# A change to a kernel

A Trainium2 kernel in raw Bass. Each change is traced through the code before it is run; then its result is given, and at the end why.

## The inputs

From the reference program:

~~~python
D_MODEL = 1024
BATCH = 1
SEQ = 512
DEPTH = 1
MOBA_HEADS = 8
MOBA_HEAD_DIM = 64
MOBA_BLOCK = 256
MOBA_TOPK = 3
MOBA_Q_CHUNK = 16
MOBA_WIDTH = MOBA_HEADS * MOBA_HEAD_DIM
DIFF_HEADS = 4
DIFF_HEAD_DIM = 64
DIFF_Q_BLOCK = 128
DIFF_WIDTH = DIFF_HEADS * 2 * DIFF_HEAD_DIM
N_BRANCHES = 2
IN_COLS = 3 * MOBA_WIDTH + 3 * DIFF_WIDTH + N_BRANCHES * D_MODEL
D_FF = -(-8 * D_MODEL // (3 * 256)) * 256
NORM_EPS = 1e-6
SUBLN_EPS = 1e-5
ALIBI_MAX_BIAS = 8.0
NEG = -1e30
GLA_HEADS = 4
GLA_DK = 64
GLA_DV = 128
GLA_GATE_RANK = 16
GLA_GATE_TAU = 16.0
GLA_CHUNK = 64
GLA_QK = GLA_HEADS * GLA_DK
GLA_V = GLA_HEADS * GLA_DV
ATTN_HEADS = 8
ATTN_HEAD_DIM = 64
ATTN_DIM = ATTN_HEADS * ATTN_HEAD_DIM
DILATED_PAIRS = ((128, 1), (512, 4), (2048, 16))
ATTN_BLOCK = 128
MIX_WIDTH = GLA_V + ATTN_DIM
IN_SPLITS = (GLA_QK, GLA_QK, GLA_V, GLA_V, GLA_GATE_RANK, ATTN_DIM, ATTN_DIM, ATTN_DIM)
IN_WIDTH = sum(IN_SPLITS)
D_FF_2 = 2816
CONV_WIDTH = 3
N_MOD = 6
EPS = 1e-6
def setup_inputs(seed=0):
    out = dict(first_inputs(seed))
    for name, value in second_inputs(seed + 1).items():
        if name != "x":
            out[name + "_2"] = value
    return out
def setup_inputs(seed=0):
    import zlib
    import numpy as np
    out = dict(_drawn_inputs(seed))
    spreads = {}
    factors = {'lam_q1': 29.962,
     'b_ada_2': 3.995,
     'norm1_g_2': 8.0,
     'gla_w_gate_2': 2.951,
     'gla_b_gate_2': 40.913,
     'gla_norm_g_2': 8.0,
     'q_norm_g_2': 8.0,
     'k_norm_g_2': 8.0,
     'norm2_g_2': 8.0,
     'conv_b_2': 8.0}
    for name, (base, spread) in spreads.items():
        noise = np.random.default_rng([zlib.crc32(name.encode()), seed]).standard_normal(out[name].shape)
        drawn = base * np.exp(spread * noise) if base else spread * noise
        out[name] = __import__('jax').numpy.asarray(drawn.astype(out[name].dtype))
    for name, factor in factors.items():
        out[name] = (out[name] * factor).astype(out[name].dtype)
    return out
~~~

## The kernel

This version passes the check below. Parts that the changes do not touch are left out, as marked.

~~~python
from contextlib import ExitStack, contextmanager
import numpy as np
import concourse.bass as bass
from concourse import mybir
F32 = mybir.dt.float32
F32R = mybir.dt.float32r
I32 = mybir.dt.int32
ACT = mybir.ActivationFunctionType
ALU = mybir.AluOpType
P = 128
S = 512
NT = S // P
D = 1024
KD = D // P
FF = 2816
NF = FF // P
SLOTS = 3
KU = 8
# ... lines 19 to 50 left out
ROUNDS = [(10, "qkgg", 0), (14, "qkgg", 4), (18, "qkgg", 8), (22, "qkgg", 12),
# ... lines 52 to 54 left out
OUTPUTS = [(first + t, half) for first, kinds, _ in ROUNDS for t, kind in enumerate(kinds)
# ... lines 56 to 64 left out
def output_of(i, t, half=0):
# ... lines 66 to 70 left out
class Waits:
    def __init__(self, eng):
        self.eng, self.n, self.loop = eng, {}, None
    def next(self, signal, ahead=0, times=1):
        unit, credit = signals[signal.name]
        key = (signal.name, ahead)
        self.n[key] = self.n.get(key, 0) + times
        value = self.n[key] - ahead + credit
        if self.loop is None:
            assert value > 0, f"below 1: {key}"
            return value * unit
        i, per, start = self.loop
        assert key in per, f"not in the loop: {key}"
        assert start[key] + times - ahead + credit > 0, f"starts below 1: {key}"
        return i * (per[key] * unit) + value * unit
    def skip(self, signal, times, ahead=0):
        key = (signal.name, ahead)
        self.n[key] = self.n.get(key, 0) + times
    def start(self, units, phase):
        for s in range(SLOTS):
            self.n[(units[s].name, 0)] = UNITS_BEFORE[phase][s]
# ... lines 92 to 105 left out
def build(nc, a, out):
    with ExitStack() as ctx:
# ... lines 108 to 120 left out
        def signal(name, unit=1, credit=0):
            sem = ctx.enter_context(nc.semaphore(name))
            signals[sem.name] = (unit, credit)
            return sem
        ident = sb("ident", [P])
        ones = sb("ones", [P])
# ... lines 127 to 137 left out
        modc = sb("modc", [48])
        mod_a = sb("mod_a", [2, 8])
        ada_sum = sb("ada_sum", [2, 2])
        eps6 = sb("eps6", [1])
# ... lines 142 to 150 left out
        xT = sb("xT", [KD, S])
        raw = sb("raw", [SLOTS, KU, P])
        w_hi = sb("w_hi", [SLOTS, KU, P], F32R)
        w_lo = sb("w_lo", [SLOTS, KU, P], F32R)
        h_at = base[0]
        h_hi = sb("h_hi", [KD, S], F32R)
        h_lo = sb("h_lo", [KD, S], F32R)
        (oT,), _ = region(h_at, ("oT", [KD, S], F32))
        tmp_at = base[0]
        hbuf = sb("hbuf", [2, S])
        sq = sb("sq", [2, S])
        sqacc = sb("sqacc", [S])
        rstd = sb("rstd", [S])
# ... lines 164 to 166 left out
        (y_hi, y_lo), work_at = region(big_at, ("y_hi", [KD, S], F32R), ("y_lo", [KD, S], F32R))
# ... lines 168 to 201 left out
        (glr, wgate, gstate, gss, grs, gbl, mi, mj, mx), small_end = region(
            big_at + 8192, ("glr", [S], F32), ("wgate", [256], F32), ("gstate", [2, 2, P], F32),
            ("gss", [2, 4], F32), ("grs", [2, 4], F32), ("gbl", [2, NCH], F32),
            ("mi", [P], I32), ("mj", [P], I32), ("mx", [P], F32))
# ... lines 206 to 210 left out
        bank = [ctx.enter_context(nc.psum_tensor(f"bank{i}", [P, S], F32)) for i in range(8)]
        G0, G1, S0, S1, T0, T1, O0, O1 = bank
# ... lines 213 to 236 left out
        split_ready = [signal(f"split_ready{s}", credit=1) for s in range(SLOTS)]
        unit_done = [signal(f"unit_done{s}", credit=1) for s in range(SLOTS)]
        ms_ready = signal("ms_ready")
        rstd_ready = signal("rstd_ready")
# ... lines 241 to 243 left out
        xr_ready = signal("xr_ready")
        n_hi = signal("n_hi")
        h_ready = signal("h_ready", credit=2)
# ... lines 247 to 263 left out
        drained_x = [signal("drained_x0", credit=1), signal("drained_x1", credit=1)]
        sq_g = [signal("sq_g0"), signal("sq_g1")]
        sq_used = [signal("sq_used0", credit=1), signal("sq_used1", credit=1)]
# ... lines 267 to 288 left out
        gv_turned = signal("gv_turned")
        gv_evac = signal("gv_evac")
        kb_turned, kb_evac = signal("kb_turned"), signal("kb_evac")
        gres_r = signal("gres_r")
        go_done = signal("go_done")
        gs_done = signal("gs_done")
        gs_ready = signal("gs_ready")
        gn_ready = signal("gn_ready")
        gon_ready = signal("gon_ready")
# ... lines 298 to 303 stand in the diff
            eng.wait_ge(unit_done[n % SLOTS], n // SLOTS + 2)
        def output_done(eng, u):
            n, half = OUTPUTS[u]
            if half:
                tile_done(eng, n)
            else:
                eng.wait_ge(half_done, HALVED.index(n) + 1)
        def dilated_bank(p, s):
            return O0 if (p, s) == (0, 2) else G[(3 * p + s) % 2]
        def wait_dilated_bank(eng, p, s):
            p, s = divmod(3 * p + s - 2, 3)
            eng.wait_ge((q_staged, k_staged, v_staged)[s], p + 1)
        def w_out_bank(t):
            return (G0, G1, O1, T0, T1)[t % 5]
# ... lines 318 to 330 left out
        def _(pool):
            w = Waits(pool)
            step = signal("pool_step")
            def then(ins):
                ins.then_inc(step, 1)
                pool.wait_ge(step, w.next(step))
# ... lines 337 to 343 left out
            pool.memset(sqacc[:, :], 0.0).then_inc(step, 1)
            pool.wait_ge(step, w.next(step))
            pool.drain().then_inc(const_ready, 1)
            for k in range(KD):
                pool.wait_ge(sq_g[k % 2], w.next(sq_g[k % 2]))
                pool.tensor_tensor(sqacc[:, :], sqacc[:, :], sq[:, k % 2, :], ALU.add).then_inc(sq_used[k % 2], 1)
                pool.wait_ge(sq_used[k % 2], w.next(sq_used[k % 2]))
# ... lines 351 to 360 left out
            with w.repeat(48, {(ada_used[0], 1): 1, (ada_used[1], 1): 1}) as t:
                for half in range(2):
                    pool.wait_ge(ada_used[half], w.next(ada_used[half], ahead=1))
                    pool.dma_start(ada[:, half, :], a["w_ada"][bass.ds(t, 1), :, half * S:half * S + S]
                                   .rearrange("t p k -> (t p) k")).then_inc(ada_in[half], 16)
# ... lines 366 to 370 left out
        def _(sp):
# ... lines 372 to 431 left out
            for g in range(2):
                w.skip(drained_x[g], 4)
            for k in range(KD):
                sp.wait_ge(drained_x[k % 2], w.next(drained_x[k % 2]))
                sp.dma_start(out[:, k, :], xT[:, k, :]).then_inc(stored, 16)
            sp.wait_ge(stored, 16 * KD)
        @block.tensor
        def _(pe):
            w = Waits(pe)
            for free in unit_done:
                pe.sem_inc(free, 1)
            def products(to, slot, hi, lo, k0=0, k1=KU, rhs0=0, K=KU, first=0, fresh=None, late=None, ready=None):
                if k0 == 0 and not ready:
                    pe.wait_ge(split_ready[slot], w.next(split_ready[slot]))
                for k in range(k0, k1):
                    if fresh:
                        pe.wait_ge(fresh, w.next(fresh))
                    if late and k == k1 - 1:
                        pe.wait_ge(late, w.next(late))
                    for n, (wt, act_) in enumerate(((w_hi, hi), (w_hi, lo), (w_lo, hi))):
                        last = pe.matmul(to[:, :], wt[:, slot, k, :], act_[:, rhs0 + k, :],
                                         start=(k == first and n == 0), stop=(k == K - 1 and n == 2))
                return last
            def unit(to, slot, hi, lo, k0=0, k1=KU, rows=None, **kw):
                if rows:
                    (k0, k_), (k_, k1) = rows
                    products(to, slot, hi, lo, k0, k_, ready=half_lo, **kw)
                    pe.wait_ge(split_ready[slot], w.next(split_ready[slot]))
                    k0 = k_
# ... lines 461 to 466 stand in the diff
                pe.wait_ge(sq_used[0], w.next(sq_used[0], times=4))
                pe.matmul(S0[:, :], ones[:, :], sqacc[:, :], start=True, stop=False)
                pe.wait_ge(sq_g[1], w.next(sq_g[1], times=4))
                pe.matmul(S0[:, :], ones[:, :], sq[:, 1, :], start=False, stop=True).then_inc(ms_ready, 1)
            def sum_squares_by_tile():
                for k in range(KD):
                    pe.wait_ge(sq_g[k % 2], w.next(sq_g[k % 2]))
                    pe.matmul(S0[:, :], ones[:, :], sq[:, k % 2, :], start=(k == 0),
                              stop=(k == KD - 1)).then_inc(sq_used[k % 2] if k < KD - 1 else ms_ready, 1)
                for g in range(2):
                    w.skip(sq_used[g], 4)
            def two_units(to, slots):
                for slot in slots:
                    pe.wait_ge(split_ready[slot], w.next(split_ready[slot]))
                for k in range(KU):
                    pe.wait_ge(h_ready, w.next(h_ready))
                    for g, slot in enumerate(slots):
                        for n, (wt, act_) in enumerate(((w_hi, h_hi), (w_hi, h_lo), (w_lo, h_hi))):
                            last = pe.matmul(to[g][:, :], wt[:, slot, k, :], act_[:, k, :],
                                             start=(k == 0 and n == 0), stop=(k == KU - 1 and n == 2))
                        if k == KU - 1:
                            last.then_inc(unit_done[slot], 1)
# ... lines 489 to 494 left out
            def qk_norm_sums(m):
                pe.wait_ge((q_staged, k_staged)[m], 1)
                pe.wait_ge(qk_rs[0], 1) if m else None
                pe.matmul(S1[:, :], blk[:, :], qk_sq[:, m, :], start=True, stop=True).then_inc(qk_ms, 1)
            def value_products(n, banks):
                slot = n % SLOTS
                pe.wait_ge(split_ready[slot], w.next(split_ready[slot]))
# ... lines 502 to 512 left out
                last.then_inc(unit_done[slot], 1)
            def turn_rstd():
                pe.wait_ge(rstd_ready, 1)
# ... lines 516 to 521 left out
            for g in range(2):
                w.skip(sq_g[g], 4)
                pe.wait_ge(sq_used[g], w.next(sq_used[g], times=4))
            pe.matmul(T1[:, :], ones[:, :], sqacc[:, :], start=True, stop=True).then_inc(ms_ready, 1)
# ... lines 526 to 533 left out
            def step(i, n):
                first, kinds, _ = ROUNDS[i]
                t, k = divmod(n, KU)
                slot = (first + t) % SLOTS
                if k == 0:
                    pe.wait_ge(split_ready[slot], w.next(split_ready[slot]))
                half = k // 4 if kinds[t] == "a" else 0
# ... lines 541 to 545 left out
                hi, lo = (y_hi, y_lo) if kinds[t] == "a" else (h_hi, h_lo)
# ... lines 547 to 608 left out
            for i in range(8):
                steps = KU * len(ROUNDS[i][1])
# ... lines 611 to 642 left out
            def branch_row(n, half, k):
                slot = n % SLOTS
# ... lines 645 to 650 left out
                if k == 3:
                    last.then_inc(unit_done[slot] if half else half_done, 1)
            for n in range(44, 48):
                pe.wait_ge(split_ready[n % SLOTS], w.next(split_ready[n % SLOTS]))
                late = 3 if n == 44 else 4
                for half in range(2):
                    for k in range(late):
                        branch_row(n, half, k)
                if n == 44:
                    pe.wait_ge(yb_ready, 8)
                    for half in range(2):
                        branch_row(n, half, 3)
            def two_tiles(hi, lo, read, times, fresh=None):
                def pair(fresh=None):
                    for s in range(2):
                        pe.wait_ge(read[s], w.next(read[s], ahead=1))
                        unit(G[s], s, hi, lo, fresh=None if s else fresh)
                if fresh:
                    pair(fresh)
                with w.repeat(times, {**{split_ready[s]: 1 for s in range(2)}, (read[0], 1): 1, (read[1], 1): 1}):
                    pair()
            def ffn(read0, read1, squares):
                def up():
                    pe.wait_ge(read1, w.next(read1, ahead=1))
                    unit(G1, 1, h_hi, h_lo)
# ... lines 676 to 685 stand in the diff
                gate()
                with w.repeat(NF - 2, {**{split_ready[s]: 1 for s in range(2)}, (read0, 1): 1, (read1, 1): 1}):
                    up()
                    gate()
            def down(read):
                pe.wait_ge(f_ready, w.next(f_ready, times=NF - 1))
                def pair(late=None):
                    for g in range(2):
                        pe.wait_ge(read[g], w.next(read[g], ahead=1))
                        unit(OB[g], 1, f_hi, f_lo, rhs0=8, K=NF)
                        unit(OB[g], 0, f_hi, f_lo, K=NF, first=-1)
                        products(OB[g], 2, f_hi, f_lo, 0, 6, rhs0=16, K=6, first=-1,
                                 late=None if g else late).then_inc(unit_done[2], 1)
                pair(f_ready)
                with w.repeat(3, {**{split_ready[s]: 2 for s in range(3)}, (read[0], 1): 1, (read[1], 1): 1}):
# ... lines 701 to 703 left out
            two_tiles(m_hi, m_lo, drained, 3, fresh=mix_ready)
# ... lines 705 to 716 left out
            for n in range(1, 12):
# ... lines 718 to 720 left out
                if n >= 5 and n < 9:
                    h = n - 5
                    pe.wait_ge(gv_staged, w.next(gv_staged))
                    if h == 0:
                        pe.wait_ge(z_copied, w.next(z_copied, times=2))
# ... lines 726 to 730 left out
                if n >= 4:
                    lv = n - 4
                    pe.wait_ge(lev_ready, w.next(lev_ready))
                    for h in range(4):
                        half = slice(64 * (h % 2), 64 * (h % 2) + 64)
# ... lines 736 to 743 left out
            pe.wait_ge(g_evac, w.next(g_evac, times=2))
            project(0, 3)
            pe.wait_ge(gv_evac, w.next(gv_evac, times=2))
            pe.wait_ge(lev_read, w.next(lev_read, times=4))
# ... lines 748 to 790 left out
            def dilated_step(i, n):
# ... lines 792 to 798 left out
                if n == 0:
                    pe.wait_ge(gy_ready, w.next(gy_ready, times=4))
# ... lines 801 to 821 left out
            for i in range(8, 12):
                steps = 24 if i < 11 else 21
# ... lines 824 to 836 left out
                if i == 8:
                    pe.wait_ge(gy_f32, w.next(gy_f32, times=2))
# ... lines 839 to 851 left out
                if i < 11:
                    dilated_fill(i, turn2, steps)
                else:
                    dilated_fill(i, turn2, OWN_VALUES)
                    pair_values(i)
                    dilated_fill(i, OWN_VALUES, steps)
            pe.wait_ge(yb_ready, 12)
            for t in range(KD):
                if t < 3:
                    unit(w_out_bank(t), t, y_hi, y_lo, 7, 8)
                elif t == 3:
                    pe.wait_ge(half_lo, 1)
                    unit(w_out_bank(t), 0, y_hi, y_lo, rows=((0, 4), (4, 8)))
# ... lines 865 to 874 stand in the diff
        def _(act):
            w = Waits(act)
            for s in (silu_r, drained[0], drained[1]):
                act.sem_inc(s, 1)
            def then(ins):
                ins.then_inc(act_step, 1)
                act.wait_ge(act_step, w.next(act_step))
            def split_hi(s, K=KU, by_halves=False):
                act.wait_ge(raw_in[s], w.next(raw_in[s]))
                act.wait_ge(unit_done[s], w.next(unit_done[s], ahead=1))
                k0 = 0
                if by_halves:
                    k0 = K // 2
                    act.activation(w_hi[:, s, 0:k0, :], raw[:, s, 0:k0, :], ACT.Copy).then_inc(half_hi, 1)
                act.activation(w_hi[:, s, k0:K, :], raw[:, s, k0:K, :], ACT.Copy).then_inc(hi_ready[s], 1)
            def square(k, src):
                act.wait_ge(sq_used[k % 2], w.next(sq_used[k % 2], ahead=1))
                act.activation(sq[:, k % 2, :], src, ACT.Square).then_inc(sq_g[k % 2], 1)
            def inverse_rms(buffered=True, sums=S0):
                act.wait_ge(ms_ready, w.next(ms_ready))
                if buffered:
# ... lines 896 to 901 stand in the diff
                    then(act.activation(hbuf[:, k % 2, :], hbuf[:, k % 2, :], ACT.Identity, scale=gain(k), bias=shift(k)))
                    act.activation(h_hi[:, k, :], hbuf[:, k % 2, :], ACT.Copy).then_inc(n_hi, 1)
            def scaled_hi(k):
                act.activation(y_hi[:, k, :], xT[:, k, :], ACT.Identity, scale=col("norm_mix_pre_g", k)).then_inc(xg_hi, 1)
            def normed_hi(k):
                act.wait_ge(n_f32, w.next(n_f32))
                act.activation(h_hi[:, k, :], hbuf[:, k % 2, :], ACT.Copy).then_inc(n_hi, 1)
            act.preload_act_table_set("natural_log_exp_and_others")
            act.wait_ge(vec_in, w.next(vec_in))
# ... lines 911 to 924 left out
            act.activation(lams[:, 2:4], lams[:, 0:2], ACT.Exp).then_inc(lam_exp, 1)
# ... lines 926 to 933 left out
            for r, from_ in enumerate((S0, S1, O0, O1)):
                act.activation(v_moba[:, r, :], from_[:, :], ACT.Identity, scale=rcol[:, r:r + 1]).then_inc(v_moba_ready, 1)
# ... lines 936 to 943 left out
            act.activation(qk[:, 0, 0, :], O0[:, :], ACT.Identity, scale=qscale[:, 0:1]).then_inc(qk_ready, 1)
            split_hi(2)
            tile_done(act, 9)
            act.activation(qk[:, 0, 1, :], O1[:, :], ACT.Copy).then_inc(qk_ready, 1)
            def exps(i, r):
                p = ROWOFF[r]
                probs_ = probs if i < 8 else probs_dil
                for m in range(2):
                    act.wait_ge(sc_read, 8 * i + 2 * r + m + 1)
                    act.activation(probs_[:, m, p:p + P * (r + 1)], probs_[:, m, p:p + P * (r + 1)], ACT.Exp, scale=-1.0,
                                   bias=negmaxs[:, r, m:m + 1], accum_out=rowsums[:, r, m:m + 1]).then_inc(e_ready, 1)
            def scale_other(i, r):
# ... lines 956 to 958 left out
                act.activation(p, p, ACT.Identity, scale=by).then_inc(w_other, 1)
            def store_turned(i, n):
                act.wait_ge(w_turned, 3 * i + n + 1)
                to, from_, sem = (((pT_moba if i < 4 else pT_dil)[:, 1, :, :], T1, turned1) if two_maps(i) else
                                  (pT_diff, T0, turned0))
                if n == 0:
                    act.activation(to[:, 0, 0:2 * P], from_[:, 0:2 * P], ACT.Copy)
                    act.activation(to[:, 1, P:2 * P], from_[:, 2 * P:3 * P], ACT.Copy).then_inc(sem, 1)
# ... lines 967 to 970 left out
            def store_output(i, t):
# ... lines 972 to 978 left out
                if kind == "q":
                    act.activation(qk[:, (i + 1) % 2, 0, :], bank_[:, :], ACT.Identity,
                                   scale=qscale[:, i + 1:i + 2]).then_inc(free, 1)
                elif kind == "k":
                    act.activation(qk[:, (i + 1) % 2, 1, :], bank_[:, :], ACT.Copy).then_inc(free, 1)
                else:
                    to = gate_to(i, t)
# ... lines 986 to 1080 left out
            def x_tile(g, c):
                act.wait_ge(drained_x[g], w.next(drained_x[g]))
                square(g, xT[:, c, :])
# ... lines 1084 to 1162 left out
            for n in range(12):
# ... lines 1164 to 1181 left out
                if n == 0:
                    act.wait_ge(z_done, w.next(z_done))
                    for t in range(2):
                        z, l = zs[t]
                        act.activation(z[:, :], TB[t][:, :], ACT.Identity, bias=col("gla_b_gate_2", t)).then_inc(z_copied, 1)
                    act.wait_ge(z_copied, w.next(z_copied, times=2))
                    for t in range(2):
# ... lines 1189 to 1191 left out
                        act.activation(l[:, :], l[:, :], ACT.Ln, bias=ones[:, 0:1]).then_inc(z_ln, 1)
                if n >= 4:
                    level_exp(n - 3)
            act.activation(qb[:, :, :], gb[:, :, :], ACT.Exp, scale=1.0 / GLA_TAU).then_inc(dec_exp, 1)
            act.activation(gbl[:, :, :], gb[:, :, P - 1:S:P], ACT.Exp, scale=1.0 / GLA_TAU).then_inc(dec_exp, 1)
            act.wait_ge(g_evac, w.next(g_evac, times=13))
            act.activation(gres[:, :, :], gres[:, :, :], ACT.Silu).then_inc(gres_r, 1)
            act.preload_act_table_set("natural_log_exp_and_others")
            def chunk_hi(c):
                act.wait_ge(gy_f32, w.next(gy_f32))
                act.activation(y_hi[:, 0:4, P * c:P * c + P], gyf[:, :].rearrange("p (h q) -> p h q", q=P),
                               ACT.Copy).then_inc(gy_hi, 1)
            for c in range(NCH):
# ... lines 1205 to 1210 left out
                act.activation(grs[:, c % 2, :], grs[:, c % 2, :], ACT.Exp, scale=-0.5).then_inc(gn_ready, 1)
# ... lines 1212 to 1242 left out
                scale_other(i, 3)
                store_turned(i, 1)
                if i < 11:
                    stage_k(p + 1)
                    split_hi(1)
                    qk_inverse_rms(p + 1, 1)
                store_turned(i, 2)
            pair_hi(11)
# ... lines 1251 to 1261 stand in the diff
            act.preload_act_table_set("silu_and_others")
            def conv_round(j, gate, up, done, free):
                act.wait_ge(unit_done[done], w.next(unit_done[done]))
                conv_tap(j + NF, up, cval, conv_v)
                if done == 1:
                    split_hi(1)
                act.wait_ge(unit_done[0], w.next(unit_done[0]))
                conv_tap(j, gate, cgate, conv_g)
# ... lines 1270 to 1273 left out
                act.activation(f_hi[:, bass.ds(j, 1), :].rearrange("p a s -> p (a s)"), fbuf[:, :], ACT.Copy).then_inc(f_hi_r, 1)
            conv_round(0, T0, T1, 2, conv_first)
            with w.repeat(NF - 1, {**two, unit_done[0]: 1, unit_done[1]: 1, conv_gd: 1, f_f32: 1}) as j:
                conv_round(j + 1, G0, G1, 1, conv_gd)
            split_hi(2, K=6)
# ... lines 1279 to 1282 left out
        def _(dve):
            w = Waits(dve)
            for free in (*sq_used, f_f32, conv_gd, conv_vd, *drained_x, *ada_used, gate_read, up_read,
                         f_ready, *split_ready, gy_ready):
                dve.sem_inc(free, 1)
            for free in (h_ready, x_ready):
                dve.sem_inc(free, 2)
            dve.sem_inc(lev_read, 4)
            def then(ins):
                ins.then_inc(dve_step, 1)
                dve.wait_ge(dve_step, w.next(dve_step))
            def at_k(t, k):
                return t[:, bass.ds(k, 1), :].rearrange("p a s -> p (a s)")
            def split_lo(s, K=KU, by_halves=False):
                k0 = 0
                if by_halves:
                    k0 = K // 2
                    dve.wait_ge(half_hi, 1)
                    dve.tensor_tensor(w_lo[:, s, 0:k0, :], raw[:, s, 0:k0, :], w_hi[:, s, 0:k0, :].bitcast(F32),
                                      ALU.subtract).then_inc(half_lo, 1)
                dve.wait_ge(hi_ready[s], w.next(hi_ready[s]))
                dve.tensor_tensor(w_lo[:, s, k0:K, :], raw[:, s, k0:K, :], w_hi[:, s, k0:K, :].bitcast(F32),
                                  ALU.subtract).then_inc(split_ready[s], 1)
            def skip_squares():
                for g in range(2):
                    w.skip(sq_g[g], 4)
                    w.skip(sq_used[g], 4)
            def skip_last_square():
                w.skip(sq_g[1], 1)
                w.skip(sq_used[1], 1)
            def add_squares(k):
                dve.wait_ge(sq_g[k % 2], w.next(sq_g[k % 2]))
                dve.tensor_tensor(sqacc[:, :], sqacc[:, :], sq[:, k % 2, :], ALU.add).then_inc(sq_used[k % 2], 1)
                dve.wait_ge(sq_used[k % 2], w.next(sq_used[k % 2]))
            def modulated_lo():
                dve.wait_ge(rstd_ready, w.next(rstd_ready))
                def lo(k):
                    dve.wait_ge(n_hi, w.next(n_hi))
                    dve.tensor_tensor(h_lo[:, k, :], hbuf[:, k % 2, :], h_hi[:, k, :].bitcast(F32),
                                      ALU.subtract).then_inc(h_ready, 1)
                for k in range(KD):
                    dve.wait_ge(h_ready, w.next(h_ready, ahead=2))
                    dve.tensor_tensor(hbuf[:, k % 2, :], xT[:, k, :], rstd[:, :], ALU.mult).then_inc(xr_ready, 1)
# ... lines 1326 to 1331 stand in the diff
                dve.wait_ge(rstd_ready, w.next(rstd_ready))
                def lo(k):
                    dve.wait_ge(n_hi, w.next(n_hi))
                    dve.scalar_tensor_tensor(out=h_lo[:, k, :], in0=xT[:, k, :], scalar=then_scaled(k),
                                             in1=h_hi[:, k, :].bitcast(F32), op0=ALU.mult, op1=ALU.subtract).then_inc(h_ready, 1)
                def scaled(k):
                    dve.wait_ge(x_ready, w.next(x_ready, ahead=2))
                    dve.scalar_tensor_tensor(out=hbuf[:, k % 2, :], in0=from_[:, k, :], scalar=gain(k),
                                             in1=rstd[:, :], op0=ALU.mult, op1=ALU.mult).then_inc(dve_step, 1)
                scaled(0)
                for k in range(KD):
# ... lines 1343 to 1345 left out
                    dve.tensor_tensor(xT[:, k, :], xT[:, k, :], hbuf[:, k % 2, :], ALU.add).then_inc(x_ready, 1)
                    if then_scaled and k >= 1:
                        lo(k - 1)
# ... lines 1349 to 1353 left out
            def scaled_lo(k):
                dve.wait_ge(xg_hi, k + 1)
                dve.scalar_tensor_tensor(out=y_lo[:, k, :], in0=xT[:, k, :], scalar=col("norm_mix_pre_g", k),
                                         in1=y_hi[:, k, :].bitcast(F32), op0=ALU.mult, op1=ALU.subtract).then_inc(xg_ready, 1)
            def normed(k):
                dve.wait_ge(h_ready, w.next(h_ready, ahead=2))
                dve.scalar_tensor_tensor(out=hbuf[:, k % 2, :], in0=xT[:, k, :], scalar=col("norm_mix_pre_g", k),
                                         in1=rstd[:, :], op0=ALU.mult, op1=ALU.mult).then_inc(n_f32, 1)
            def normed_lo(k):
                dve.wait_ge(n_hi, w.next(n_hi))
                dve.tensor_tensor(h_lo[:, k, :], hbuf[:, k % 2, :], h_hi[:, k, :].bitcast(F32),
                                  ALU.subtract).then_inc(h_ready, 1)
# ... lines 1366 to 1382 left out
            dve.tensor_copy(rcol[:, :], T0[:, 0:NT]).then_inc(rcol_ready, 1)
            split_lo(2)
            dve.wait_ge(rstd_ready, w.next(rstd_ready))
# ... lines 1386 to 1443 left out
            def store_turned(i, n):
                if not two_maps(i):
                    return
                to = pT_moba if i < 4 else pT_dil
# ... lines 1448 to 1588 left out
            def modulation(t, parity):
                for half in range(2):
                    dve.wait_ge(ada_in[half], w.next(ada_in[half]))
                    dve.tensor_tensor_reduce(ada[:, half, :], ada[:, half, :], cond[:, half * S:half * S + S], 1.0, 0.0,
                                             ALU.mult, ALU.add, ada_sum[:, parity, half:half + 1]).then_inc(ada_used[half], 1)
                for half in range(2):
                    dve.wait_ge(ada_used[half], w.next(ada_used[half]))
                dve.tensor_tensor(modc[:, bass.ds(t, 1)], ada_sum[:, parity, 0:1], ada_sum[:, parity, 1:2],
                                  ALU.add).then_inc(mod_sum[parity], 1)
            def gated_row(j, second=False):
# ... lines 1599 to 1601 left out
                else:
                    dve.tensor_tensor(cval[:, :], G1[:, :], rstd[:, :], ALU.mult).then_inc(up_read, 1)
# ... lines 1604 to 1607 left out
                dve.tensor_tensor(cgate[:, :], G0[:, :], rstd[:, :], ALU.mult).then_inc(gate_read, 1)
# ... lines 1609 to 1612 left out
                dve.wait_ge(f_ready, w.next(f_ready, ahead=1))
# ... lines 1614 to 1621 left out
            def down(each, more, last=None, follows=False, seventh=None):
# ... lines 1623 to 1629 left out
                for g in range(2):
                    for s in DOWN:
# ... lines 1632 to 1636 left out
                        if g == 0 or follows and s < 2:
                            split_lo(s, K=(6 if s == 2 else KU))
            clear_sum()
            split_lo(2, K=6)
# ... lines 1641 to 1645 left out
                modulation(46, 0)
                modulation(47, 1)
            down(square_and_modulation, {**sums, ada_in[0]: 2, ada_in[1]: 2, ada_used[0]: 2, ada_used[1]: 2}, skip_last_square, follows=True,
                 seventh=last_squares_and_modulation)
            for parity in range(2):
                dve.wait_ge(mod_sum[parity], 24)
            then(dve.tensor_tensor(modc[:, :], modc[:, :], cols[:, VEC_AT["b_ada_2"]:VEC_AT["b_ada_2"] + 48], ALU.add))
            for n, name in enumerate(("norm1_g_2", "norm2_g_2")):
                then(dve.tensor_scalar(mod_a[:, n, :], modc[:, 24 * n + 8:24 * n + 16], 1.0, None, ALU.add))
# ... lines 1655 to 1663 stand in the diff
            then(dve.tensor_tensor(mj[:, :], mi[:, :], mj[:, :], ALU.is_gt))
            for n, h in enumerate(LEVELS):
                then(dve.tensor_scalar(gon[:, 0:P], mx[:, :], float(h), None, ALU.is_ge))
                then(dve.tensor_scalar(gon[:, P:2 * P], mx[:, :], float(2 * h), None, ALU.is_lt))
                then(dve.tensor_tensor(gon[:, 0:P], gon[:, 0:P], gon[:, P:2 * P], ALU.mult))
                then(dve.tensor_tensor(masks[:, n + 1, :], gon[:, 0:P], mj[:, :], ALU.mult))
            then(dve.tensor_scalar(masks[:, 0, :], mx[:, :], 0.0, None, ALU.is_equal))
            for n in (2, 3, 4):
                split_lo(gla_slot(n))
            zs = ((gz, gl), (gvs, gyf))
            for t in range(2):
                z, l = zs[t]
                dve.wait_ge(z_ln, w.next(z_ln))
                then(dve.scalar_tensor_tensor(out=l[:, :], in0=z[:, :], scalar=0.0, in1=l[:, :], op0=ALU.min, op1=ALU.subtract))
                for c in range(NCH):
                    last = dve.tensor_tensor_scan(gb[:, t, P * c:P * c + P], ones[:, :], l[:, P * c:P * c + P], 0.0,
                                                  ALU.mult, ALU.add)
                last.then_inc(b_ready, 1)
            dve.wait_ge(b_ready, w.next(b_ready, times=2))
# ... lines 1683 to 1685 left out
            def level_arg(n):
                e = lev[:, n % 2, :, :]
                if n == 8:
                    b4 = gb[:, :, :].rearrange("p t (c s) -> p (t c) s", s=P)
                    dve.tensor_tensor(e.rearrange("p t (c s) -> p (t c) s", s=P), b4[:, :, P - 1:P].broadcast_to([P, 2 * NCH, P]),
                                      b4, ALU.subtract).then_inc(lev_arg, 1)
# ... lines 1692 to 1696 left out
                dve.tensor_tensor(e1, b1, ref, ALU.subtract).then_inc(lev_arg, 1)
# ... lines 1698 to 1709 left out
            def level_pick(n):
                for h in range(4):
                    dve.wait_ge(lev_read, w.next(lev_read, ahead=4))
                    dve.wait_ge(lev_done, w.next(lev_done))
                    dve.copy_predicated(gacc[:, h, :].rearrange("p (c s) -> p c s", s=P),
                                        masks[:, n:n + 1, :].broadcast_to([P, NCH, P]),
                                        (S0, S1, O0, O1)[h][:, :].rearrange("p (c s) -> p c s", s=P)).then_inc(lev_read, 1)
            dve.wait_ge(g_evac, w.next(g_evac, times=5))
            dve.sem_inc(lev_ready, 1)
# ... lines 1719 to 1763 left out
            for c in range(NCH):
                if c < NCH - 1:
                    dve.wait_ge(gs_done, w.next(gs_done))
                    for h in range(4):
                        t, half = h // 2, slice(64 * (h % 2), 64 * (h % 2) + 64)
# ... lines 1769 to 1824 left out
                store_turned(i, 2)
            pair_lo(11)
            clear_sum()
            def add_to_x(mod, s, banks):
                def each(g, c):
                    dve.wait_ge(unit_done[g if s is None else s], w.next(unit_done[g if s is None else s]))
                    dve.scalar_tensor_tensor(out=at_k(xT, c), in0=banks[g][:, :], scalar=modc[:, bass.ds(c + mod, 1)],
                                             in1=at_k(xT, c), op0=ALU.mult, op1=ALU.add).then_inc(drained_x[g], 1)
                return each
# ... lines 1834 to 1847 stand in the diff
                                              in1=to[:, 2:S], op0=ALU.mult, op1=ALU.add))
                dve.scalar_tensor_tensor(out=to[:, 1:S], in0=bank_[:, 0:S - 1], scalar=col("conv_w_2", t + 2 * NF),
                                         in1=to[:, 1:S], op0=ALU.mult, op1=ALU.add).then_inc(done, 1)
            def conv_gated(j, gate, up, free0, free1):
                conv_taps(j + NF, up, cval, conv_v, free1)
                if free1 is conv_vd:
                    split_lo(1)
                conv_taps(j, gate, cgate, conv_g, free0)
                split_lo(0)
                dve.wait_ge(silu_r, w.next(silu_r))
                dve.wait_ge(free1, w.next(free1))
                dve.wait_ge(f_ready, w.next(f_ready, ahead=1))
                finish_f(j)
            conv_gated(0, T0, T1, conv_first, conv_up)
            with w.repeat(NF - 1, {**two, conv_g: 1, conv_v: 1, dve_step: 2, silu_r: 1, conv_vd: 1, f_f32: 1, f_hi_r: 1, (f_ready, 1): 1}) as j:
                conv_gated(j + 1, G0, G1, conv_gd, conv_vd)
            split_lo(2, K=6)
# ... lines 1865 to 1869 left out
def kernel(**inputs):
# ... lines 1871 to 1892 left out
    parts = []
# ... lines 1894 to 1901 left out
    parts += [np.tile(slopes, (P, 1)).astype(np.float32), by_half.astype(np.float32), by_slope.astype(np.float32)]
# ... lines 1903 to 1914 left out
~~~

## The check

Each version is built for the chip and then run in the instruction-level simulator with its race detector on. The run must end, and the outputs must be finite and agree with the reference within bounds. A version can fail by a data race, a semaphore race, a deadlock, NaN or inf, wrong values, a read of memory that it has not written, or a refusal by the build. The simulator fills memory that was never written with NaN and refuses most reads of bytes that still belong to an earlier tile.

## Change 1, to the kernel above

~~~diff
--- before.py
+++ after.py
@@ -298,6 +298,9 @@
         gy_done = signal("gy_done")
         gy_f32, gy_hi, gy_ready = signal("gy_f32"), signal("gy_hi"), signal("gy_ready", credit=1)
         stored = signal("stored", 16)
+        half_out, half_sq, half_x = signal("half_out"), signal("half_sq"), signal("half_x")
+        TOKENS = (slice(0, S // 2), slice(S // 2, S))
+        SUMS = (S0, O0)
         def col(name, k=0):
             return cols[:, bass.ds(k + VEC_AT[name], 1)]
         def tile_done(eng, n):
@@ -461,6 +464,51 @@
                 last = products(to, slot, hi, lo, k0, k1, **kw)
                 if k1 == KU:
                     last.then_inc(unit_done[slot], 1)
+            def sum_of_half(h):
+                signal_ = sq_g[1] if h else half_sq
+                pe.wait_ge(signal_, w.next(signal_, times=4 if h else 1))
+                pe.matmul(SUMS[h][:, TOKENS[h]], ones[:, :], sq[:, 1, TOKENS[h]], start=False, stop=True).then_inc(ms_ready, 1)
+            def last_tile_by_halves(to, parts, hi, lo, fresh=None):
+                for slot, K, rhs0 in parts:
+                    pe.wait_ge(split_ready[slot], w.next(split_ready[slot]))
+                steps = [(slot, k, rhs0 + k, k == K - 1) for slot, K, rhs0 in parts for k in range(K)]
+                for h, t in enumerate(TOKENS):
+                    for n, (slot, k, rhs, ends) in enumerate(steps):
+                        if h and n == 3:
+                            sum_of_half(0)
+                        for m, (wt, act_) in enumerate(((w_hi, hi), (w_hi, lo), (w_lo, hi))):
+                            last = pe.matmul(to[h][:, t], wt[:, slot, k, :], act_[:, rhs, t], start=(n == 0 and m == 0),
+                                             stop=(n == len(steps) - 1 and m == 2))
+                        if h and ends:
+                            last.then_inc(unit_done[slot], 1)
+                    if h == 0:
+                        last.then_inc(half_out, 1)
+                        w.skip(sq_g[0], 4)
+                        w.skip(sq_used[1], 4)
+                        pe.wait_ge(sq_used[0], w.next(sq_used[0], times=4))
+                        for half, of in enumerate(TOKENS):
+                            pe.matmul(SUMS[half][:, of], ones[:, :], sqacc[:, of], start=True, stop=False)
+            def three_units_by_halves(to, slots, lag, between):
+                for slot in slots[0:2]:
+                    pe.wait_ge(split_ready[slot], w.next(split_ready[slot]))
+                for n in range(2 * KU + lag):
+                    if n == lag:
+                        pe.wait_ge(split_ready[slots[2]], w.next(split_ready[slots[2]]))
+                    if n < 2 * KU:
+                        pe.wait_ge(h_ready, w.next(h_ready))
+                    for g, slot in enumerate(slots):
+                        i = n - lag if g == 2 else n
+                        if not 0 <= i < 2 * KU:
+                            continue
+                        h, k = divmod(i, KU)
+                        t = TOKENS[h]
+                        for m, (wt, act_) in enumerate(((w_hi, h_hi), (w_hi, h_lo), (w_lo, h_hi))):
+                            last = pe.matmul(to[g][:, t], wt[:, slot, k, :], act_[:, k, t],
+                                             start=(k == 0 and m == 0), stop=(k == KU - 1 and m == 2))
+                        if i == 2 * KU - 1:
+                            last.then_inc(unit_done[slot], 1)
+                    if n in between:
+                        between[n]()
             def sum_squares():
                 w.skip(sq_g[0], 4)
                 w.skip(sq_used[1], 4)
@@ -676,10 +724,11 @@
                 def gate():
                     pe.wait_ge(read0, w.next(read0, ahead=1))
                     unit(G0, 0, h_hi, h_lo)
-                two_units((T0, T1), (0, 2))
                 if not squares:
-                    up()
+                    pe.wait_ge(read1, w.next(read1, ahead=1))
+                    three_units_by_halves((T0, T1, G1), (0, 2, 1), 4, {1: lambda: sum_of_half(1)})
                 else:
+                    two_units((T0, T1), (0, 2))
                     unit(S1, 1, h_hi, h_lo)
                     pe.wait_ge(x_sum, 1)
                     pe.matmul(S0[:, :], ones[:, :], sqacc[:, :], start=True, stop=True).then_inc(ms_ready, 1)
@@ -865,10 +914,12 @@
                 else:
                     if t >= 5:
                         pe.wait_ge(drained_x[(t - 5) % 2], (t - 5) // 2 + 2)
-                    unit(w_out_bank(t), t % SLOTS, y_hi, y_lo)
+                    if t < KD - 1:
+                        unit(w_out_bank(t), t % SLOTS, y_hi, y_lo)
+                    else:
+                        last_tile_by_halves((w_out_bank(t), S1), [(t % SLOTS, KU, 0)], y_hi, y_lo)
             for g in range(2):
                 w.skip(drained_x[g], 4, ahead=1)
-            sum_squares()
             ffn(conv_gd, conv_vd, False)
             down(drained_x)
         @block.scalar
@@ -896,6 +947,22 @@
                     act.sem_inc(sq_used[1], 1)
                 then(act.activation(rstd[:, :], sums[:, :], ACT.Ln, scale=1.0 / D, bias=eps6[:, :]))
                 act.activation(rstd[:, :], rstd[:, :], ACT.Exp, scale=-0.5).then_inc(rstd_ready, 1)
+            def inverse_rms_of_half(h):
+                t = TOKENS[h]
+                act.wait_ge(ms_ready, w.next(ms_ready))
+                if h:
+                    act.sem_inc(sq_used[1], 1)
+                then(act.activation(rstd[:, t], SUMS[h][:, t], ACT.Ln, scale=1.0 / D, bias=eps6[:, :]))
+                act.activation(rstd[:, t], rstd[:, t], ACT.Exp, scale=-0.5).then_inc(rstd_ready, 1)
+            def modulated_hi_by_halves(gain, shift, between):
+                for i in range(2 * KD):
+                    h, k = divmod(i, KD)
+                    t = TOKENS[h]
+                    act.wait_ge(xr_ready, w.next(xr_ready))
+                    then(act.activation(hbuf[:, k % 2, t], hbuf[:, k % 2, t], ACT.Identity, scale=gain(k), bias=shift(k)))
+                    act.activation(h_hi[:, k, t], hbuf[:, k % 2, t], ACT.Copy).then_inc(n_hi, 1)
+                    if i in between:
+                        between[i]()
             def modulated_hi(gain, shift):
                 for k in range(KD):
                     act.wait_ge(xr_ready, w.next(xr_ready))
@@ -1251,11 +1318,18 @@
             for t in range(KD - 1):
                 split_hi(t % SLOTS, by_halves=(t == 0))
                 x_tile(t % 2, t)
-            x_tile(1, 7)
-            w.start(unit_done, "ffn_2")
-            inverse_rms()
-            split_hi(1)
-            modulated_hi(lambda k: mod_a[:, 1, k:k + 1], lambda k: modc[:, 24 + k:25 + k])
+            act.wait_ge(sq_used[1], w.next(sq_used[1], ahead=1))
+            act.wait_ge(half_x, w.next(half_x))
+            act.activation(sq[:, 1, TOKENS[0]], xT[:, 7, TOKENS[0]], ACT.Square).then_inc(half_sq, 1)
+            inverse_rms_of_half(0)
+            def square_of_second_half():
+                act.wait_ge(drained_x[1], w.next(drained_x[1]))
+                act.activation(sq[:, 1, TOKENS[1]], xT[:, 7, TOKENS[1]], ACT.Square).then_inc(sq_g[1], 1)
+            def third_tile_hi():
+                w.start(unit_done, "ffn_2")
+                split_hi(1)
+            modulated_hi_by_halves(lambda k: mod_a[:, 1, k:k + 1], lambda k: modc[:, 24 + k:25 + k],
+                                   {1: square_of_second_half, 2: third_tile_hi, 4: lambda: inverse_rms_of_half(1)})
             def conv_tap(t, bank_, to, ready):
                 act.activation(to[:, :], bank_[:, :], ACT.Identity, scale=col("conv_w_2", t + 88),
                                bias=col("conv_b_2", t)).then_inc(ready, 1)
@@ -1326,6 +1400,26 @@
                     if k >= 1:
                         lo(k - 1)
                 lo(KD - 1)
+            def modulated_lo_by_halves(between):
+                def lo(i):
+                    h, k = divmod(i, KD)
+                    t = TOKENS[h]
+                    dve.wait_ge(n_hi, w.next(n_hi))
+                    dve.tensor_tensor(h_lo[:, k, t], hbuf[:, k % 2, t], h_hi[:, k, t].bitcast(F32),
+                                      ALU.subtract).then_inc(h_ready, 1)
+                for i in range(2 * KD):
+                    h, k = divmod(i, KD)
+                    if h and k == 0:
+                        lo(i - 1)
+                    if k == 0:
+                        dve.wait_ge(rstd_ready, w.next(rstd_ready))
+                    dve.wait_ge(h_ready, w.next(h_ready, ahead=2))
+                    dve.tensor_tensor(hbuf[:, k % 2, TOKENS[h]], xT[:, k, TOKENS[h]], rstd[:, TOKENS[h]], ALU.mult).then_inc(xr_ready, 1)
+                    if k:
+                        lo(i - 1)
+                    if i in between:
+                        between[i]()
+                lo(2 * KD - 1)
             def clear_sum():
                 then(dve.memset(sqacc[:, :], 0.0))
             def post_norm(from_, gain, then_scaled=None):
@@ -1655,9 +1749,9 @@
                 then(dve.tensor_tensor(mod_a[:, n, :], mod_a[:, n, :], cols[:, VEC_AT[name]:VEC_AT[name] + 8], ALU.mult))
             post_norm(oT, lambda k: col("norm_ffn_post_g", k))
             split_lo(2)
-            then(dve.memset(gstate[:, :, :, :], 0.0))
             dve.memset(gacc[:, :, :], 0.0).then_inc(m2_free, 1)
             modulated_lo()
+            then(dve.memset(gstate[:, :, :, :], 0.0))
             dve.wait_ge(const_ready, w.next(const_ready, times=2))
             then(dve.tensor_tensor(masks[:, 0, :], mi[:, :], mj[:, :], ALU.bitwise_xor))
             then(dve.tensor_copy(mx[:, :], masks[:, 0, :]))
@@ -1834,14 +1928,19 @@
             w.start(unit_done, "w_out_2")
             for t in range(KD):
                 slot = t % SLOTS
-                dve.wait_ge(unit_done[slot], w.next(unit_done[slot]))
-                dve.scalar_tensor_tensor(out=xT[:, t, :], in0=w_out_bank(t)[:, :], scalar=modc[:, 16 + t:17 + t],
-                                         in1=xT[:, t, :], op0=ALU.mult, op1=ALU.add).then_inc(drained_x[t % 2], 1)
                 if t < KD - 1:
+                    dve.wait_ge(unit_done[slot], w.next(unit_done[slot]))
+                    dve.scalar_tensor_tensor(out=xT[:, t, :], in0=w_out_bank(t)[:, :], scalar=modc[:, 16 + t:17 + t],
+                                             in1=xT[:, t, :], op0=ALU.mult, op1=ALU.add).then_inc(drained_x[t % 2], 1)
                     split_lo(slot, by_halves=(t == 0))
                     add_squares(t % 2)
-            modulated_lo()
-            split_lo(1)
+            def last_x(h):
+                ready, done = ((half_out, half_x), (unit_done[1], drained_x[1]))[h]
+                dve.wait_ge(ready, w.next(ready))
+                dve.scalar_tensor_tensor(out=xT[:, 7, TOKENS[h]], in0=(w_out_bank(7), S1)[h][:, TOKENS[h]], scalar=modc[:, 23:24],
+                                         in1=xT[:, 7, TOKENS[h]], op0=ALU.mult, op1=ALU.add).then_inc(done, 1)
+            last_x(0)
+            modulated_lo_by_halves({1: lambda: last_x(1), 3: lambda: split_lo(1)})
             def conv_taps(t, bank_, to, ready, done):
                 dve.wait_ge(ready, w.next(ready))
                 then(dve.scalar_tensor_tensor(out=to[:, 2:S], in0=bank_[:, 0:S - 2], scalar=col("conv_w_2", t),
~~~

### Trace

1. Hunks, in order.
 - Signals: `half_out`, `half_sq` and `half_x` are added, with `TOKENS` (columns 0:256 and 256:512) and `SUMS = (S0, O0)`.
 - PE helpers: `sum_of_half`, `last_tile_by_halves` and `three_units_by_halves` touch O1, S1, S0, O0, T0, T1, G1, `sq`, `sqacc`, `unit_done`, `ms_ready`, `h_ready`.
 - `ffn`, non-squares branch: one interleaved call replaces `two_units` plus `up()`.
 - PE loop: tile 7 goes by halves, and `sum_squares()` is removed.
 - ACT: half-wise `rstd`, half-wise `h_hi`, and reordered calls around tile 7.
 - DVE: half-wise `h_lo`; the `gstate` memset moves behind `modulated_lo()`; tile 7's update is split into `last_x(0)` and `last_x(1)`.

2. PE tile 7, banks. `w_out_bank(7)` is index 2, O1; its slot is 1. O1 last served t=2. `pe.wait_ge(drained_x[0], 3)` equals the credit 1 plus the t=0 and t=2 drains, so O1 is free. Half 0 writes O1[:,0:256] and increments `half_out`. Half 1 writes S1[:,256:512]. DVE therefore reads O1 while PE writes S1: different banks, no collision. Are S1, S0 and O0 free of attention readers? The passing code already finishes its tiles in G0, G1 and O1 after `pe.wait_ge(yb_ready, 12)` and then reuses S0. The printed `qk_norm_sums` use of S1 waits for the first `q_staged` or `k_staged`, and scores in a pair must be read before its output row exists. The exact last O0 reader stands in left-out lines, so nothing is claimed against it.

3. The squares sum. After half 0, PE waits `sq_used[0]` times=4, which is the add of t=6. DVE waits for each add before going on, so t=5's add in group 1 precedes it. All seven squares are in `sqacc`. Then S0[:,0:256] and O0[:,256:512] get `start=True`. The closing matmuls use `start=False`. Could another `start=True` clear their bits meanwhile? The Trainium skill's PSUM page says the clear covers the whole bank. Between the pairs, PE writes only O1/S1, T0, T1 (G1 starts at n=4), never S0 or O0 again. Each sum bank gets one start. It closes.

4. Counts for the sum. `sum_of_half(0)` waits `half_sq` 1; `sum_of_half(1)` waits `sq_g[1]` times=4. Group 1 increments come from t=1,3,5 and `square_of_second_half`: four. The skips of `sq_g[0]` and `sq_used[1]` match the removed function. `ms_ready` gets two increments and ACT waits twice; `rstd_ready` gets two and DVE waits twice. The group-1 square buffer is rewritten only after `sq_used[1]` with ahead=1, the t=5 add; one such wait replaces one inside `square`. The `sem_inc(sq_used[1], 1)` is kept once, under `if h`.

5. Does the half chain start? DVE finishes t=6 and runs `last_x(0)`: wait `half_out`, write xT[:,7,0:256], increment `half_x`. PE's `half_out` does not depend on that add. ACT squares the half and increments `half_sq`. PE at h=1, n=3 does the sum, `ms_ready`. ACT produces `rstd` half 0. DVE i=0 passes `rstd_ready`.

6. Interleave by hand.
 - DVE i=0: hbuf[0], xr 1. i=1: hbuf[1], xr 2, lo(0) after n_hi 1, then `last_x(1)` waiting `unit_done[1]`, which PE gives after h=1 without needing anything later.
 - ACT i=0, i=1, then waits `drained_x[1]`: supplied by `last_x(1)`. It squares half 1.
 - DVE i=2: lo(1). ACT i=2, then `split_hi(1)`.
 - DVE i=3: lo(2), then `split_lo(1)` waiting `hi_ready[1]`, supplied after ACT i=2. ACT i=3 needs xr 4, which DVE sent before the split.
 - ACT i=4: n_hi 5 is sent, then `inverse_rms_of_half(1)` waits `ms_ready`. PE performs that at n=1, needing only two h_ready increments and `sq_g[1]`. No cycle.
 - DVE i=8: lo(7) first, then `rstd_ready` a second time, then hbuf[0, 256:512]; k=0 skips a second lo. i=9 does lo(8); the tail does lo(15). Sixteen lo's, sixteen n_hi, sixteen xr.

7. Buffer reuse in hbuf. The wait `h_ready` ahead=2 with credit 2 at trip i demands lo(i-2) done, and that lo waited for ACT's copy of the same slot. So writer, in-place ACT pass (`then`), copy and subtract are chained. ACT writes `rstd[:, 256:512]` while DVE reads columns 0:256: disjoint.

8. DVE same-engine read after write: trip 7 reads xT[:,7,0:256]. The Trainium skill's VectorE page warns that program order is insufficient. The first `rstd_ready` comes after ACT waited `half_x`, so it orders the write. Trip 15 reads the second half; the second `rstd_ready` descends from `sq_g[1]`, which followed `drained_x[1]`. Both close.

9. `three_units_by_halves((T0, T1, G1), (0, 2, 1), 4, ...)`. n runs 0..19; h_ready is waited for n<16, matching 16 increments. At n=4 it waits `split_ready[1]`, given at DVE trip 3, and the third unit's i = n-4. T0/T1 finish at n=15, G1 at n=19, one `unit_done` each. For G1, i=0 uses h index 0, already waited. Starting half 1 with `start=True` clears the bits for the bank, but half 0 is finished and its data stays. Is G1 free? It held t=6; its drain precedes the fourth `sq_used[0]`, waited in step 3. T0 and T1 held t=3 and t=4, drained earlier still. Nobody reads them until `unit_done`.

10. Slot bookkeeping. Splits at t=5 and t=6 fill slots 2 and 0 for the first ffn units; slot 1 is refilled only after tile 7's single `unit_done[1]`. `split_hi(1)` runs after `w.start(unit_done, "ffn_2")`; no unit_done wait by ACT lies between. `drained_x[1]` still gets four increments, so the SP skip of 4 and PE's ahead skip stay true. DVE waits `unit_done[1]` for t=1, 4 and 7. `read1` is still waited once with ahead=1, so the following repeat starts from the same counts.

11. Early h_hi writes. They now overlap PE reading `y_hi`, `y_lo` for tile 7. y is at `big_at`, h at `h_at`; separate. Ln, Exp, Identity and Copy run before `preload_act_table_set("silu_and_others")`, so the table set still fits.

12. `gstate` memset. It now follows `modulated_lo()` but still precedes the masks, `b_ready` work and `lev_ready` signals. `gstate` has its own range in the `region` call, beside `mi`, `mj` and others. Its first PE reader is in left-out lines, yet chunk work needs decay values that DVE makes later. The memset was not what guarded `m2_free`; that rides on gacc's memset. No fault shows.

13. Operands: 256-column fp32 and F32R matmuls within one bank, ACT and DVE on PSUM reads with one PSUM input each, legal. Three more semaphores; the total cannot be formed.

14. Forecast: every count balances and the cross-engine chain has no cycle. The riskiest new access is the overlap on G1 and the split sum in O0; the fourth `sq_used[0]` wait closes G1, and the single start per sum bank closes the other. The remaining doubt is O0's and S1's last attention readers in left-out lines. A pass is expected.

Verdict before the run: it passes the check (chance of passing: 88 in 100).

### Result

The version passed the check.

## Why change 1 passed

A near version failed with a data race:

~~~text
PsumBankConflict: PSUM bank conflict (core 0): DVE READ(bank7) and the earlier PE WRITE(bank7) both use PSUM bank 7, partitions 0-31, and nothing orders them: the earlier instruction is PE instruction #4362 and engine DVE is only synchronized with PE instructions through #4352.
Prior Instruction I-4364 :  PE Matmult out=[dt.float32@bank7_set+256:[[512, 128], [1, 256]]] in=[dt.float32r@y_hi_83_set+1280:[[4096, 128], [1, 256]], dt.float32r@w_lo_73_set+1280:[[3072, 128], [1, 128]]] start_tensor_calc=False stop_tensor_calc=False tile_size=(128, 128) tile_position=(0, 0) 
[cut]
~~~

From that version to this one (the hunks that bear on the fault; 4 others are left out):

~~~diff
--- before.py
+++ after.py
@@ -477,5 +478,5 @@
                             sum_of_half(0)
                         for m, (wt, act_) in enumerate(((w_hi, hi), (w_hi, lo), (w_lo, hi))):
-                            last = pe.matmul(to[:, t], wt[:, slot, k, :], act_[:, rhs, t], start=(n == 0 and m == 0),
+                            last = pe.matmul(to[h][:, t], wt[:, slot, k, :], act_[:, rhs, t], start=(n == 0 and m == 0),
                                              stop=(n == len(steps) - 1 and m == 2))
                         if h and ends:
@@ -916,5 +918,5 @@
                         unit(w_out_bank(t), t % SLOTS, y_hi, y_lo)
                     else:
-                        last_tile_by_halves(w_out_bank(t), [(t % SLOTS, KU, 0)], y_hi, y_lo)
+                        last_tile_by_halves((w_out_bank(t), S1), [(t % SLOTS, KU, 0)], y_hi, y_lo)
             for g in range(2):
                 w.skip(drained_x[g], 4, ahead=1)
@@ -1936,5 +1938,5 @@
                 ready, done = ((half_out, half_x), (unit_done[1], drained_x[1]))[h]
                 dve.wait_ge(ready, w.next(ready))
-                dve.scalar_tensor_tensor(out=xT[:, 7, TOKENS[h]], in0=w_out_bank(7)[:, TOKENS[h]], scalar=modc[:, 23:24],
+                dve.scalar_tensor_tensor(out=xT[:, 7, TOKENS[h]], in0=(w_out_bank(7), S1)[h][:, TOKENS[h]], scalar=modc[:, 23:24],
                                          in1=xT[:, 7, TOKENS[h]], op0=ALU.mult, op1=ALU.add).then_inc(done, 1)
             last_x(0)
~~~

The weakest place is output tile 7. DVE starts `last_x(0)` on `half_out`, while PE, after its wait on `sq_used[0]` and the start of the sums, goes on to columns 256:512 without waiting for that read. `w_out_bank(7)` is `O1`, bank 7, so with a single bank DVE would read one half while PE writes the other.

The near version did that. Its matmul wrote `to[:, t]` and DVE read `w_out_bank(7)[:, TOKENS[h]]` for both halves. The message names a PE write at bank7 +256. Its operands decode to k = 2 of half 1: `w_lo` offset 1280 = 1024 + 2·128, and `y_hi` offset 1280 = 2·512 + 256. The DVE instruction is not named; it is likely the read in `last_x(0)`, synchronized only through PE #4352.

Disjoint columns do not help. The PSUM page's rule, which the message enforces, counts bank and 32-partition quadrant. The passing code uses `(w_out_bank(t), S1)` with `to[h][:, t]`, and DVE reads `(w_out_bank(7), S1)[h]`. `S1` is read only after `unit_done[1]`.

The `SUMS` split is not what the message shows to be needed. By the printed code ACT finishes the first Ln through `then` before it issues the square that PE's second sum waits for. The hunks left out do not show whether the near version had one sum bank or two, but its count fits one: if #4352 is the last product of half 0, #4362 is ten further, nine products and a single start matmul, where this version issues two. The run therefore does not test the split on its own.

On a chip. No chip run of this version is shown, and a pass in the simulator leaves that open.

The trace in hindsight. The forecast was right. Step 2 decided it: it placed half 0 in `O1`, half 1 in `S1`, and said DVE reads one while PE writes the other.
Step 3, "PE writes only O1/S1, T0, T1": between the start matmuls and the closing sums PE writes `S1`, `T0` and `T1`; `O1` was finished before.
Step 6, "needing only two h_ready increments and `sq_g[1]`": PE also waits `read1`, `split_ready[0]` and `split_ready[2]`; the two splits come from t=6 and t=5, so no cycle follows.
Steps 2 and 12 left doubts on unprinted lines: the last attention readers of `S1` and `O0`, and the first reader of `gstate`. The simulator pass settles these for this check only.

To carry over. When a tile is drained by column halves while PE still computes the other half, check that the halves lie in different PSUM banks, since disjoint columns of the same partitions in one bank still collide.
